# A change to a kernel

A Trainium2 kernel in raw Bass. Each change is traced through the code before it is run; then its result is given, and at the end why.

## The inputs

From the reference program:

~~~python
D_MODEL = 1024
BATCH = 1
SEQ = 1024
DEPTH = 1
D_MIX = D_MODEL
D_SGU = D_MIX // 2
SGU_HEADS = 8
SGU_HEAD_DIM = D_SGU // SGU_HEADS
SGU_CHUNK = 128
D_GLA = D_MIX - D_SGU
GLA_HEADS = 4
GLA_DK = D_GLA // 2
GLA_HEAD_K = GLA_DK // GLA_HEADS
GLA_HEAD_V = D_GLA // GLA_HEADS
GLA_GATE_RANK = 16
GLA_TAU = 16.0
GLA_CHUNK = 64
D_IN = 2 * D_SGU + 2 * GLA_DK + 2 * D_GLA + GLA_GATE_RANK
N_EXPERTS = 32
TOP_K = 4
D_EXPERT = D_MODEL
SWIGLU_LIMIT = 7.0
SWIGLU_ALPHA = 1.702
MOE_BLOCK = 128
EPS = 1e-6
kernel_name = "hybrid_sgu_gla_moe_block"
_drawn_inputs = setup_inputs
def setup_inputs(seed: int = 0) -> dict:
    key = jax.random.key(seed)
    ks = jax.random.split(key, 26)
    f32 = jnp.float32
    L = DEPTH
    def nrm(k, shape, scale):
        return jax.random.normal(k, shape, f32) * scale
    def gain(k, shape):
        return 1.0 + 0.05 * jax.random.normal(k, shape, f32)
    return {
        "x": jax.random.normal(ks[0], (BATCH, SEQ, D_MODEL), f32),
        "c": jax.random.normal(ks[1], (BATCH, D_MODEL), f32),
        "w_ada": nrm(ks[2], (L, D_MODEL, 6 * D_MODEL), 0.5 * D_MODEL ** -0.5),
        "b_ada": nrm(ks[3], (L, 6 * D_MODEL), 0.02),
        "g_pre_mix": gain(ks[4], (L, D_MODEL)),
        "w_in": nrm(ks[5], (L, D_MODEL, D_IN), D_MODEL ** -0.5),
        "g_sgu_v": gain(ks[6], (L, D_SGU)),
        "w_s": nrm(ks[7], (L, SGU_HEADS, SGU_CHUNK, SGU_CHUNK), SGU_CHUNK ** -0.5),
        "b_s": gain(ks[8], (L, SGU_HEADS, SGU_CHUNK)),
        "w_gk2": nrm(ks[9], (L, GLA_GATE_RANK, GLA_DK), GLA_GATE_RANK ** -0.5),
        "b_gk": nrm(ks[10], (L, GLA_DK), 0.1),
        "g_gla_out": gain(ks[11], (L, GLA_HEAD_V)),
        "w_out": nrm(ks[12], (L, D_MIX, D_MODEL), D_MIX ** -0.5),
        "g_post_mix": gain(ks[13], (L, D_MODEL)),
        "g_pre_ffn": gain(ks[14], (L, D_MODEL)),
        "w_router": nrm(ks[15], (L, D_MODEL, N_EXPERTS), D_MODEL ** -0.5),
        "b_router": nrm(ks[16], (L, N_EXPERTS), 0.01),
        "w_gate": nrm(ks[17], (L, N_EXPERTS, D_MODEL, D_EXPERT), D_MODEL ** -0.5),
        "b_gate": nrm(ks[18], (L, N_EXPERTS, D_EXPERT), 0.01),
        "w_up": nrm(ks[19], (L, N_EXPERTS, D_MODEL, D_EXPERT), D_MODEL ** -0.5),
        "b_up": nrm(ks[20], (L, N_EXPERTS, D_EXPERT), 0.01),
        "w_down": nrm(ks[21], (L, N_EXPERTS, D_EXPERT, D_MODEL), D_EXPERT ** -0.5),
        "b_down": nrm(ks[22], (L, N_EXPERTS, D_MODEL), 0.01),
        "g_post_ffn": gain(ks[23], (L, D_MODEL)),
    }
def setup_inputs(seed=0):
    import zlib
    import numpy as np
    out = dict(_drawn_inputs(seed))
    spreads = {}
    factors = {'g_sgu_v': 3.391,
     'b_s': 2.865,
     'b_gk': 2.676,
     'g_gla_out': 2.751,
     'b_router': 2.708,
     'b_gate': 8.0,
     'b_up': 8.0,
     'b_down': 8.0,
     'g_post_ffn': 4.039}
    for name, (base, spread) in spreads.items():
        noise = np.random.default_rng([zlib.crc32(name.encode()), seed]).standard_normal(out[name].shape)
        drawn = base * np.exp(spread * noise) if base else spread * noise
        out[name] = __import__('jax').numpy.asarray(drawn.astype(out[name].dtype))
    for name, factor in factors.items():
        out[name] = (out[name] * factor).astype(out[name].dtype)
    return out
~~~

## The kernel

This version passes the check below. Parts that the changes do not touch are left out, as marked.

~~~python
from contextlib import ExitStack
import concourse.bass as bass
from concourse import mybir
F32 = mybir.dt.float32
I32 = mybir.dt.int32
U32 = mybir.dt.uint32
ALU = mybir.AluOpType
ACT = mybir.ActivationFunctionType
AX_X = mybir.AxisListType.X
P = 128
D = 1024
KD = D // P
T = 1024
NT = T // P
DS = 512
SH, SHD = 8, 64
GH, GV = 4, 128
DK = 64
CH = 64
RANK = 16
DIN = 2576
E = 32
TOPK = 4
BLK = 3
CAP = BLK * P
NCHUNK = -(-T // CAP)
COLS = NCHUNK * BLK
TPITCH = 512
NCOL = (E + 1) * COLS
EMPTY = 1 << 20
NOVER = (NCHUNK - 1) * E
WIDTHS = [w for w in range(64, 320, 32) if w < CAP] + [CAP]
NS = 4
LIMIT = 7.0
ALPHA = 1.702
EPS = 1e-6
SPARE = KD * DIN
class Chain:
    def __init__(self, eng, sem):
        self.eng, self.sem, self.n = eng, sem, 0
    def restart(self):
        self.eng.sem_clear(self.sem)
        self.n = 0
    def settle(self):
        self.n += 1
        self.eng.sem_inc(self.sem, 1)
        self.eng.wait_ge(self.sem, self.n)
    def link(self, ins):
        self.n += 1
        ins.then_inc(self.sem, 1)
        self.eng.wait_ge(self.sem, self.n)
def hybrid_block(nc, a, out):
    ctx = ExitStack()
    with ctx:
        def sb(name, shape, dt=F32):
            return ctx.enter_context(nc.sbuf_tensor(name, shape, dt))
        def sem(name):
            return ctx.enter_context(nc.semaphore(name))
        def dram(name, shape, dt=F32):
            return nc.dram_tensor(name, shape, dt, kind="Internal").ap()
# ... lines 61 to 65 left out
        W = sb("W", [P, 6 * 4096])
        WO = sb("WO", [P, 8192])
        BIG = sb("BIG", [P, 6144])
# ... lines 69 to 71 left out
        def spare(*shape):
# ... lines 73 to 77 left out
            assert lo + size <= 6 * 4096
            v = W[:, lo:lo + size]
            if len(shape) == 2:
                v = v.rearrange("p (a b) -> p a b", a=shape[0])
# ... lines 82 to 85 left out
        w_out = WO[:, :].rearrange("p (k n) -> p k n", k=KD)
        xg = WO[:, 0:BLK * D].rearrange("p (b d) -> p b d", b=BLK)
        xT = WO[:, BLK * D:2 * BLK * D].rearrange("p (k n) -> p k n", k=KD)
        g_sb = WO[:, 6144:6144 + 2 * CAP].rearrange("p (a n) -> p a n", a=2)
# ... lines 90 to 127 left out
        br = sb("br", [P, E])
        ident = sb("ident", [P, P])
        ones = sb("ones", [P, P])
        before = sb("before", [P, P])
# ... lines 132 to 165 left out
        slot = sb("slot", [P, TOPK], I32)
        sslot = sb("sslot", [P, TOPK], I32)
        probs = sb("probs", [P, NT, TOPK])
        wden = sb("wden", [P, NT, E])
        pcur = sb("pcur", [P, TOPK])
        pcur4 = sb("pcur4", [P, NS * TOPK])
        bgT = sb("bgT", [P, E, KD])
        buT = sb("buT", [P, E, KD])
        bcur = sb("bcur", [P, 2, KD])
        sidx = sb("sidx", [P, NCOL], I32)
        scol = sb("scol", [P, BLK], I32)
        scur = sb("scur", [P, BLK], I32)
        gcur = sb("gcur", [P, BLK], I32)
        cnti = sb("cnti", [1, E + 1], I32)
        overn = sb("overn", [1, NOVER], I32)
        overo = sb("overo", [1, NOVER], I32)
        overf = osq[0:1, 0:3 * NOVER].rearrange("p (a n) -> p a n", a=3)
        overt = sb("overt", [1, 1], I32)
        ps = [ctx.enter_context(nc.psum_tensor(f"ps{i}", [P, 512], F32)) for i in range(8)]
        T0, T1, R0, R1, QK, ZB, SG, OB = ps
        TD = ps[4:8]
        c_in = sem("c_in")
        c2_in = sem("c2_in")
        x_loaded = sem("x_loaded")
        wout_in = sem("wout_in")
        h_stored = sem("h_stored")
        n2_stored = sem("n2_stored")
        pool_c = sem("pool_c")
        dve_c = sem("dve_c")
        sp_c = sem("sp_c")
        act_c = sem("act_c")
        const_ready = sem("const_ready")
        silu_ready = sem("silu_ready")
        ada_read = sem("ada_read")
        acc_ready = sem("acc_ready")
        sums_done = sem("sums_done")
        ada_evac = sem("ada_evac")
        gate2_ready = sem("gate2_ready")
        gate2_stored = sem("gate2_stored")
        rows_in = sem("rows_in")
        wst_done = sem("wst_done")
        wst_evac = sem("wst_evac")
        wst_masked = sem("wst_masked")
# ... lines 209 to 267 left out
        psum_init = sem("psum_init")
        xgt_done = sem("xgt_done")
        xTa = sem("xTa")
        xTd = sem("xTd")
        gup_done = sem("gup_done")
        gup_free = sem("gup_free")
        g_ready = sem("g_ready")
        sig_ready = sem("sig_ready")
        hid_ready = sem("hid_ready")
        down_done = sem("down_done")
        yo_ready = sem("yo_ready")
        yo_free = sem("yo_free")
        moe_done = sem("moe_done")
        bd_in = sem("bd_in")
        wcur_ready = sem("wcur_ready")
# ... lines 283 to 294 left out
        piece_in = [sem(f"piece_in{s}") for s in range(6)]
# ... lines 296 to 303 left out
        N_CONST = 14
        MODS = (1, 0, 2, 3, 4, 5)
        ADA = [(m, half) for m in MODS for half in (0, 1)]
        EARLY = 4
        MOD_BANKS = (R0, R1, (R0, R1), SG, R0, R1)
        def x_rows(t):
            return a["x"][0, bass.ds(t * P, P), :]
        def xrow(t):
            return xh[:, bass.ds(t % 3, 1), :].rearrange("p a d -> p (a d)")
        def rowbuf(t, j):
            return rows[:, bass.ds(t % 2, 1), j, :].rearrange("p a n -> p (a n)")
        def stage4(i):
            lo = i * 6144
            return W[:, lo:lo + 4096], W[:, lo + 4096:lo + 5120], W[:, lo + 5120:lo + 6144]
# ... lines 318 to 322 left out
        def bias_banks(i):
            return ((R0, R1), (T0, T1))[i % 2]
        def bcast_row(src, n):
            return src.rearrange("(o n) -> o n", o=1).broadcast_to((P, n))
        def overflow(eng, body):
            over = eng.value_load(overt[0:1, 0:1], min_val=0, max_val=NOVER)
            with eng.If(over > 0):
                with eng.Fori(0, NOVER) as j:
                    left = eng.value_load(overn[0:1, bass.ds(j, 1)], min_val=-T, max_val=T)
                    nth = eng.value_load(overo[0:1, bass.ds(j, 1)], min_val=0, max_val=NOVER)
                    with eng.If(left > 0):
                        body(j % E, j // E + 1, nth, left)
        block = ctx.enter_context(nc.Block())
        @block.sync
        def _(sp):
            def load_ada(n):
                m, half = ADA[n]
                if n >= 2:
                    sp.wait_ge(ada_read, n - 1)
                sp.dma_start(ada[n % 2], a["w_ada"][0].rearrange("(p k) n -> p k n", k=KD)[
                                 :, half * (KD // 2):(half + 1) * (KD // 2), m * D:(m + 1) * D]).then_inc(ada_in[n % 2], 16)
            def column(src):
                return src.rearrange("(p k) -> p k", k=KD)
# ... lines 346 to 368 left out
            for j, (lo, hi) in enumerate(((0, D), (D, DIN))):
                sp.dma_start(w_in[:, :, lo:hi], w_in_v[:, :, lo:hi]).then_inc(win_in[j], 16)
            sp.wait_ge(wst_evac, 2)
            for t in (1, 2):
# ... lines 373 to 383 left out
            def store(t):
                ch.restart()
                sp.wait_ge(h_ready, t + 1)
                ch.settle()
                sp.dma_start(h_dram[bass.ds(t * P, P), :], xrow(t)).then_inc(h_stored, 16)
                sp.wait_ge(n2_ready, t + 1)
                sp.dma_start(n2_dram[bass.ds(t * P, P), :], hn[:]).then_inc(n2_stored, 16)
                sp.wait_ge(n2_stored, t * 16 + 16)
                sp.sem_inc(hn_free, 1)
# ... lines 393 to 402 left out
            def load_expert(e, n):
                gate, up, down = (a[w][0, bass.ds(e, 1), :, :] for w in ("w_gate", "w_up", "w_down"))
                for s in range(6):
                    if n is not None:
                        if s < 2:
                            sp.wait_ge(gup_done, n * KD - 4)
                        elif s < 4:
                            sp.wait_ge(gup_done, n * KD)
                        else:
                            sp.wait_ge(down_done, n * BLK)
                    elif s == 5:
# ... lines 414 to 416 left out
                    if s < 4:
                        src = (gate if s % 2 == 0 else up).rearrange("e (p k) f -> p (e k) f", k=KD)[
                            :, :, (s // 2) * 512:(s // 2) * 512 + 512]
                        dst = pieces[s].rearrange("p (k f) -> p k f", k=KD)
                    else:
                        src = down.rearrange("e (k p) d -> p (e k) d", p=P)[:, (s - 4) * 4:(s - 4) * 4 + 4, :]
                        dst = pieces[s].rearrange("p (k f) -> p k f", k=4)
                    sp.dma_start(dst, src).then_inc(piece_in[s], 16)
            sp.wait_ge(glow_done, NT)
            load_expert(0, None)
            sp.wait_ge(gate2_stored, 16)
            for dst, src in ((gate2, bcast_row(gate2_dram[0], D)),
                             (bdown, a["b_down"][0])):
                sp.dma_start(dst, src).then_inc(g2_in, 16)
            with sp.Fori(1, E) as e:
                load_expert(e, e)
            sp.wait_ge(cnt_ready, 1)
            overflow(sp, lambda e, c, nth, left: load_expert(e, nth + E))
            sp.wait_ge(moe_done, 1)
            def load_y(t, i):
                yb, hb, _ = stage4(i)
                sp.dma_start(yb, y_dram.rearrange("(t k) d -> t (k d)", k=TOPK)[bass.ds(t * P, P), :]
                             ).then_inc(y_in[i], 16)
                sp.dma_start(hb, h_dram[bass.ds(t * P, P), :]).then_inc(hb_in[i], 16)
            def store_out(j, i):
                sp.wait_ge(o_ready[i], j + 1)
                sp.dma_start(out[0, (j * NS + i) * P:(j * NS + i + 1) * P, :], stage4(i)[2]).then_inc(out_stored[i], 16)
            for i in range(NS):
                load_y(i, i)
                sp.sem_inc(oslot_free[i], 1)
            for j in range(NT // NS):
                for i in range(NS):
# ... lines 449 to 451 left out
                for i in range(NS):
                    sp.wait_ge(out_stored[i], (j + 1) * 16)
                    sp.sem_inc(oslot_free[i], 1)
        @block.gpsimd
        def _(pool):
            ch = Chain(pool, pool_c)
            link = ch.link
            g = nc.gpsimd
            link(g.memset(ident[:], 0.0))
            link(g.affine_select(out=ident[:], in_=ident[:], compare_op=ALU.not_equal, fill=1.0, base=0,
                                 pattern=[[-1, P]], channel_multiplier=1))
            link(g.memset(ones[:], 1.0))
# ... lines 464 to 479 left out
            link(g.memset(sidx[:], EMPTY))
            pool.sem_inc(slot_free, 1)
            pool.sem_inc(const_ready, 1)
            slots = slot_dram.rearrange("(p c) o -> p (c o)", p=P)[:, 0:NCOL]
            g.dma_start(slots, sidx[:]).then_inc(prefill_in, 16)
            pool.wait_ge(wst_evac, 1)
            g.affine_select(out=wsT, in_=wsT, compare_op=ALU.is_ge, fill=0.0, base=0,
                            pattern=[[0, SH], [1, P]], channel_multiplier=-1).then_inc(wst_masked, 1)
            pool.wait_ge(prefill_in, 16)
            with pool.Fori(0, NT) as t:
                ch.restart()
                pool.wait_ge(slot_ready, t + 1)
                ch.settle()
                link(g.tensor_copy(sslot[:], slot[:]))
                for k in range(TOPK):
                    g.indirect_dma_start(out=slot_dram[:, :], out_offset=bass.IndirectOffsetOnAxis(ap=sslot[:, k:k + 1], axis=0),
                                         in_=vcur[:, k:k + 1], in_offset=None,
                                         bounds_check=P * TPITCH - 1, oob_is_err=False).then_inc(scattered[k], 16)
                for k in range(TOPK):
                    pool.wait_ge(scattered[k], t * 16 + 16)
                pool.sem_inc(slot_free, 1)
            g.dma_start(sidx[:], slots).then_inc(table_in, 16)
            pool.wait_ge(gidx_ready, 1)
            pool.wait_ge(cnt_ready, 1)
            pool.wait_ge(n2_stored, 16 * NT)
            pool.wait_ge(mix_done, NT)
            def gather(col):
                link(g.tensor_copy(gcur[:], gidx[:, bass.ds(col, BLK)]))
                for b in range(BLK):
                    g.indirect_dma_start(out=xg[:, b, :], out_offset=None, in_=n2_dram[:, :],
                                         in_offset=bass.IndirectOffsetOnAxis(ap=gcur[:, b:b + 1], axis=0),
                                         bounds_check=T - 1, oob_is_err=False).then_inc(xg_in[b], 16)
            def scatter(col, m):
                link(g.tensor_copy(scol[:], sidx[:, bass.ds(col, BLK)]))
                pool.wait_ge(yo_ready, m * BLK + (BLK + 1))
                ch.settle()
                link(g.tensor_copy(scur[:], scol[:]))
                for b in range(BLK):
                    g.indirect_dma_start(out=y_dram[:, :], out_offset=bass.IndirectOffsetOnAxis(ap=scur[:, b:b + 1], axis=0),
                                         in_=yo[:, b, :], in_offset=None,
                                         bounds_check=T * TOPK - 1, oob_is_err=False).then_inc(y_stored[b], 16)
                for b in range(BLK):
                    pool.wait_ge(y_stored[b], m * 16 + 16)
                pool.sem_inc(yo_free, 1)
            ch.restart()
            link(g.memset(xg, 0.0))
            gather(0)
            pool.sem_inc(yo_free, 1)
            with pool.Fori(0, E) as e:
                ch.restart()
                pool.wait_ge(xgt_done, e * (2 * BLK) + 2 * BLK)
                for b in range(BLK):
                    pool.wait_ge(xg_in[b], e * 16 + 16)
                ch.settle()
                gather(e * COLS + COLS)
                scatter(e * COLS, e)
            def again(e, c, nth, left):
                ch.restart()
                pool.wait_ge(xgt_done, nth * (2 * BLK) + (E + 1) * 2 * BLK)
                for b in range(BLK):
                    pool.wait_ge(xg_in[b], nth * 16 + (E + 1) * 16)
                ch.settle()
                gather(e * COLS + c * BLK)
                scatter(e * COLS + c * BLK, nth + E)
            overflow(pool, again)
            for b in range(BLK):
                pool.wait_ge(xg_in[b], 16 * (E + 1))
            pool.sem_inc(moe_done, 1)
        @block.tensor
        def _(pe):
            mm, tr = nc.tensor.matmul, nc.tensor.transpose
            def four(bank, src, k0=0):
                for k in range(4):
                    last = tr(bank[:, k * P:(k + 1) * P], src(k0 + k), ident[:])
                return last
            def by_k(buf):
                v = buf.rearrange("p (q k) -> p k q", k=KD)
                return lambda k: v[:, k, :]
            def modulation(o):
                pe.wait_ge(acc_ready, o + 1)
                part = acc[:, o % 2, :]
                if MODS[o] == 2:
                    pe.wait_ge(ada_evac, 2)
                    for c, bank in ((0, R0), (1, R1)):
                        last = mm(bank[:, :], ones[:], part[:, c * 512:(c + 1) * 512], start=True, stop=True)
                else:
                    if o > 3:
                        pe.wait_ge(ada_evac, 3)
                    columns = part.rearrange("p (q j) -> p j q", j=KD)
                    for j in range(KD):
                        last = mm(MOD_BANKS[o][:, j:j + 1], columns[:, j, :], ones[:, 0:1], start=True, stop=True)
                last.then_inc(sums_done, 1)
            def project_rows(bank, lo, done, n=None):
                for k in range(KD):
                    if n is not None and k % 4 == 0:
                        pe.wait_ge(nT_ready, n + k // 4)
                    last = mm(bank[:, :], nT[:, k, :], w_in[:, k, lo:lo + 512], start=(k == 0), stop=(k == KD - 1))
                last.then_inc(done, 1)
            def project_T():
                for j in range(4):
                    for k in range(KD):
                        last = mm(QK[:, j * P:(j + 1) * P], w_in[:, k, D + j * P:D + (j + 1) * P], nT[:, k, :],
                                  start=(k == 0), stop=(k == KD - 1))
                last.then_inc(qk_done, 1)
                for k in range(KD):
                    last = mm(ZB[0:RANK, 0:P], w_in[:, k, DIN - RANK:DIN], nT[:, k, :], start=(k == 0), stop=(k == KD - 1))
                last.then_inc(glow_done, 1)
            def transpose_x(t):
                pe.wait_ge(xn_ready, t + 1)
                four(T0, by_k(xn[:]))
                four(T1, by_k(xn[:]), 4).then_inc(xt_done, 1)
# ... lines 591 to 594 left out
            pe.wait_ge(wst_evac, 1)
            tr(T0[:, 0:SH], xn[0:SH, 0:P], ident[0:SH, 0:SH])
            tr(T0[:, 16:18], xn[0:2, P:2 * P], ident[0:2, 0:2])
            for k in range(KD):
                tr(T0[:, 64 + k * E:64 + (k + 1) * E], cat[0:E, k * P:(k + 1) * P], ident[0:E, 0:E])
            for k in range(KD):
                last = tr(T1[:, 64 + k * E:64 + (k + 1) * E], xh[0:E, 1, k * P:(k + 1) * P], ident[0:E, 0:E])
            last.then_inc(wst_done, 1)
            modulation(0)
# ... lines 604 to 621 left out
            def tile(t, back, ahead):
                def value(h):
                    return rows[:, bass.ds(t % 2, 1), 2, h * GV:(h + 1) * GV].rearrange("p a n -> p (a n)")
# ... lines 625 to 627 left out
                for j in range(2):
                    last = mm(ZB[:, P + j * P:P + (j + 1) * P], wgk[:, j * P:(j + 1) * P], glT[:], start=True, stop=True)
                last.then_inc(z_done, 1)
                if ahead:
# ... lines 632 to 640 left out
                for j in range(2):
                    last = tr(T0[:, j * P:(j + 1) * P], kdT[:, j, :], ident[:])
                last.then_inc(kdt_done, 1)
                for h in range(GH):
                    last = mm(OB[:, h * P:(h + 1) * P], ks[:, h // 2, :], qz[:, h % 2, h // 2, :], start=True, stop=True)
                last.then_inc(s_done, 1)
                if ahead:
                    pe.wait_ge(gu_ready, t + 2)
                pe.wait_ge(vh_ready, t + 1)
                for h in range(SH):
                    last = mm(SG[:, h * SHD:(h + 1) * SHD], wsT[:, h, :],
                              rows[:, bass.ds(t % 2, 1), 1, h * SHD:(h + 1) * SHD].rearrange("p a n -> p (a n)"),
                              start=True, stop=True)
                last.then_inc(sgu_done, 1)
                pe.wait_ge(kdz_ready, t + 1)
                for c, bank in ((0, T1), (1, ZB)):
                    for h in range(GH):
                        last = mm(bank[:, h * P:(h + 1) * P], kdz[:, c, (h // 2) * P:(h // 2 + 1) * P],
                                  value(h), start=True, stop=True)
                last.then_inc(ds_done, 1)
                if ahead:
# ... lines 662 to 666 left out
                for h in range(GH):
                    mm(QK[:, h * GV:(h + 1) * GV], Sm[:, h, :], value(h), start=True, stop=False, skip_group_check=True)
                    for c in range(2):
                        last = mm(QK[c * CH:(c + 1) * CH, h * GV:(h + 1) * GV], qz[:, h % 2, h // 2, c * CH:(c + 1) * CH],
                                  state[:, c, h // 2, :], start=False, stop=(c == 1), skip_group_check=True)
                last.then_inc(o_done, 1)
                if ahead:
# ... lines 674 to 683 left out
                for k0, ready in ((0, None), (4, catTa)):
                    for j, bank in ((0, R0), (1, R1)):
# ... lines 686 to 689 left out
                        for k in range(k0, k0 + 4):
                            last = mm(bank[:, :], catT[:, k, :], w_out[:, k, j * 512:(j + 1) * 512],
                                      start=(k == 0), stop=(k == KD - 1), skip_group_check=True)
                last.then_inc(mix_done, 1)
                if ahead:
                    pe.wait_ge(st0_ready, t + 1)
                    project_T()
            def transpose_n2(t):
                pe.wait_ge(n2_ready, t + 1)
                four(T0, by_k(hn[:]))
                four(T1, by_k(hn[:]), 4).then_inc(n2t_done, 1)
            def logits(t):
                pe.wait_ge(n2T_ready, t * 2 + 2)
                for k in range(KD):
                    last = mm(ZB[:, 0:E], catT[:, k, :], wr[:, k, :], start=(k == 0), stop=(k == KD - 1))
                last.then_inc(lg_done, 1)
            def ranks(t):
                pe.wait_ge(chosen_ready, t + 1)
                mm(OB[:, 0:E], before[:], chosen[:], start=True, stop=False)
                mm(OB[:, 0:E], ones[:], csum[:], start=False, stop=True).then_inc(cum_done, 1)
            tile(0, False, 2)
            with pe.Fori(1, NT - 2) as t:
                tile(t, True, 2)
            tile(NT - 2, True, 1)
            tile(NT - 1, True, 0)
            transpose_n2(NT - 1)
            pe.wait_ge(st0_ready, NT)
            logits(NT - 1)
            ranks(NT - 1)
            pe.wait_ge(slot_ready, NT)
            mm(OB[:, 0:E], ones[:], csum[:], start=True, stop=True).then_inc(cnt_done, 1)
            def transpose_rows(m, cnt):
                for b in range(BLK):
                    if b == 2:
                        pe.wait_ge(xTa, m * BLK + 1)
                        pe.wait_ge(xTd, m * BLK + 1)
                    def full():
                        pe.wait_ge(xg_in[b], m * 16 + 16)
                        for half in range(2):
                            four(TD[(2 * b + half) % 4], by_k(xg[:, b, :]), 4 * half).then_inc(xgt_done, 1)
                    if b == 0:
                        full()
                    else:
                        with pe.If(cnt > b * P):
                            full()
                        with pe.Else():
                            for half in range(2):
                                mm(TD[(2 * b + half) % 4][:, 0:64], ident[:], ident[:, 0:64], start=True, stop=True
                                   ).then_inc(xgt_done, 1)
            def gate_up(m, width):
                for f in range(KD):
                    s = f // 4 * 2
                    if f % 4 == 0:
                        pe.wait_ge(piece_in[s], m * 16 + 16)
                        pe.wait_ge(piece_in[s + 1], m * 16 + 16)
                    pe.wait_ge(gup_free, m * KD + (f + 1))
                    for piece, bank in ((pieces[s], ps[f % 2]), (pieces[s + 1], ps[2 + f % 2])):
                        w = piece.rearrange("p (k f) -> p k f", k=KD)
                        for k in range(KD):
                            last = mm(bank[:, 0:width], w[:, k, (f % 4) * P:(f % 4 + 1) * P], xT[:, k, 0:width],
                                      start=(k == 0), stop=(k == KD - 1))
                    last.then_inc(gup_done, 1)
            def gate_up_by_count(m, cnt, widths=WIDTHS):
                if len(widths) == 1:
                    gate_up(m, widths[0])
                else:
                    mid = len(widths) // 2
                    with pe.If(cnt <= widths[mid - 1]):
                        gate_up_by_count(m, cnt, widths[:mid])
                    with pe.Else():
                        gate_up_by_count(m, cnt, widths[mid:])
            def down(m, cnt):
                for b in range(BLK):
                    lo, hi = (TD[2], TD[3]) if b % 2 == 0 else (TD[0], TD[1])
                    if b == 0:
                        pe.wait_ge(piece_in[4], m * 16 + 16)
                        pe.wait_ge(piece_in[5], m * 16 + 16)
                    if b < 2:
                        pe.wait_ge(xTa, m * BLK + (BLK + min(b + 2, BLK)))
                        pe.wait_ge(xTd, m * BLK + (BLK + min(b + 2, BLK)))
                    def full():
                        if b == 2:
                            pe.wait_ge(yo_ready, m * BLK + 2)
                        for t in range(KD):
                            if b == 0:
                                pe.wait_ge(hid_ready, m * KD + (t + 1))
                            w = pieces[4 + t // 4].rearrange("p (k f) -> p k f", k=4)
                            for j, bank in ((0, lo), (1, hi)):
                                last = mm(bank[:, :], hT[:, t, b * P:(b + 1) * P], w[:, t % 4, j * 512:(j + 1) * 512],
                                          start=(t == 0), stop=(t == KD - 1))
                        last.then_inc(down_done, 1)
                    if b == 0:
                        full()
                    else:
                        with pe.If(cnt > b * P):
                            full()
                        with pe.Else():
                            mm(ps[0][:, 0:64], ident[:], ident[:, 0:64], start=True, stop=True).then_inc(down_done, 1)
            def one_pass(m, cnt, following):
                pe.wait_ge(xTa, m * BLK + BLK)
                pe.wait_ge(xTd, m * BLK + BLK)
                gate_up_by_count(m, cnt)
                pe.wait_ge(yo_ready, m * BLK + 1)
                transpose_rows(m + 1, following)
                down(m, cnt)
            pe.wait_ge(cnt_ready, 1)
            pe.wait_ge(psum_init, 1)
            transpose_rows(0, pe.value_load(cnti[0:1, 0:1], min_val=0, max_val=T))
            with pe.Fori(0, E) as e:
                cnt = pe.value_load(cnti[0:1, bass.ds(e, 1)], min_val=0, max_val=T)
                following = pe.value_load(cnti[0:1, bass.ds(e + 1, 1)], min_val=0, max_val=T)
                one_pass(e, cnt, following)
            def again(e, c, nth, left):
                pe.wait_ge(yo_ready, nth * BLK + (E * BLK + 1))
                transpose_rows(nth + (E + 1), left)
                pe.wait_ge(xTa, nth * BLK + (E + 2) * BLK)
                pe.wait_ge(xTd, nth * BLK + (E + 2) * BLK)
                gate_up_by_count(nth + E, left)
                down(nth + E, left)
            overflow(pe, again)
            pe.wait_ge(g2_in, 32)
            with pe.Fori(0, NT // NS) as j:
                pe.wait_ge(wcur_ready, j + 1)
                for i in range(NS):
                    last = tr(T0[0:E, i * P:(i + 1) * P], wcur[:, i * E:(i + 1) * E], ident[:])
                last.then_inc(wdt_done, 1)
                pe.wait_ge(wdT_ready, j + 1)
                for i in range(NS):
                    if i >= 2:
                        pe.wait_ge(bias_read, j * NS + (i - 1))
                    for c, bank in enumerate(bias_banks(i)):
                        last = mm(bank[:, :], wdT[:, i * P:(i + 1) * P], bdown[:, c * 512:(c + 1) * 512], start=True, stop=True)
                    last.then_inc(bias_done, 1)
        @block.scalar
        def _(act):
            ch = Chain(act, act_c)
            link = ch.link
            A = nc.scalar.activation
            def root(dst, src, n, done):
                A(dst, src, ACT.Sqrt, bias=eps[:, 0:1], scale=1.0 / n).then_inc(done, 1)
            def x_stats(t):
                act.wait_ge(x_loaded, t * 16 + 16)
                act.wait_ge(xt_done, t)
                link(A(xn[:], xrow(t), ACT.Square, accum_out=xs[:, 0:1]))
                root(xs[:, 1:2], xs[:, 0:1], D, xstat)
            def gelu_uv(t, u, v):
                act.wait_ge(u_done, t + 1)
                A(rowbuf(t, 0), u[:, :], ACT.Gelu_apprx_tanh).then_inc(gu_ready, 1)
                act.wait_ge(v_done, t + 1)
                A(rowbuf(t, 1), v[:, :], ACT.Gelu_apprx_tanh).then_inc(gv_ready, 1)
            def v_root(t):
                act.wait_ge(vsum_ready, t + 1)
                root(vs[:, 1, :], vs[:, 0, :], SHD, vrstd_ready)
            def copy_value(t, bank):
                act.wait_ge(vv_done, t + 1)
                A(rowbuf(t, 2), bank[:, :], ACT.Copy).then_inc(vv_ready, 1)
            def silu_r(t, bank):
                act.wait_ge(r_done, t + 1)
                A(rowbuf(t, 3), bank[:, :], ACT.Silu).then_inc(sr_ready, 1)
            def copy_glow(t):
                act.wait_ge(glow_done, t + 1)
                A(glT[:], ZB[0:RANK, 0:P], ACT.Copy).then_inc(gl_ready, 1)
            act.sem_inc(yo_ready, 1)
            act.wait_ge(c_in, 16)
            A(siluc[:], ccol[:], ACT.Silu).then_inc(silu_ready, 1)
            act.wait_ge(const_ready, 1)
            act.wait_ge(x_loaded, 16)
            act.wait_ge(wst_evac, 2)
            link(A(xn[:], xrow(0), ACT.Square, accum_out=xs[:, 0:1]))
            root(xs[:, 1:2], xs[:, 0:1], D, xstat)
            gelu_uv(0, OB, T1)
            v_root(0)
            x_stats(1)
            copy_value(0, OB)
            silu_r(0, T1)
            copy_glow(0)
            def tile(t, back, ahead):
                ch.restart()
                act.wait_ge(z_ready, t + 1)
                link(A(az, zb, ACT.Abs))
                link(A(az, az, ACT.Exp, scale=-1.0))
                A(az, az, ACT.Ln, bias=1.0).then_inc(lnz_ready, 1)
                act.wait_ge(bc_ready, t + 1)
                A(eb[:], bc[:], ACT.Exp, scale=1.0 / 16)
# ... lines 874 to 902 left out
            def exps(t):
                act.wait_ge(dif_ready, t + 1)
                A(ex4[:], dif4[:], ACT.Exp, accum_out=exsum[:, 0:1]).then_inc(ex_ready, 1)
            tile(0, False, 2)
            with act.Fori(1, NT - 2) as t:
                tile(t, True, 2)
            tile(NT - 2, True, 1)
            tile(NT - 1, True, 0)
            exps(NT - 1)
            def fills(m):
                for b in range(BLK):
                    act.wait_ge(xgt_done, m * (2 * BLK) + (2 * b + 1))
                    for k in range(4):
                        last = A(xT[:, k, b * P:(b + 1) * P], TD[2 * b % 4][:, k * P:(k + 1) * P], ACT.Identity,
                                 bias=B2[:, k:k + 1], scale=A2[:, k:k + 1])
                    last.then_inc(xTa, 1)
            def sigmoids(m):
                for f in range(KD):
                    act.wait_ge(g_ready, m * KD + (f + 1))
                    A(s_sb[:, f % 2, :], g_sb[:, f % 2, :], ACT.Sigmoid, scale=ALPHA).then_inc(sig_ready, 1)
            def down_rows(m):
                act.wait_ge(yo_free, m + 1)
                for b in range(BLK):
                    lo, hi = (TD[2], TD[3]) if b % 2 == 0 else (TD[0], TD[1])
                    act.wait_ge(down_done, m * BLK + (b + 1))
                    A(yo[:, b, 0:512], lo[:, :], ACT.Copy)
                    A(yo[:, b, 512:D], hi[:, :], ACT.Copy).then_inc(yo_ready, 1)
            act.wait_ge(cnt_ready, 1)
            act.wait_ge(psum_init, 1)
            fills(0)
            with act.Fori(0, E) as e:
                sigmoids(e)
                fills(e + 1)
                down_rows(e)
            def again(e, c, nth, left):
                fills(nth + (E + 1))
                sigmoids(nth + E)
                down_rows(nth + E)
            overflow(act, again)
            act.wait_ge(g2_in, 32)
            with act.Fori(0, NT // NS) as j:
                ch.restart()
                for i in range(NS):
                    act.wait_ge(f_ready, j * NS + (i + 1))
                    link(A(junk4, stage4(i)[0][:, 0:D], ACT.Square, accum_out=os_[:, 0, i:i + 1]))
                    root(os_[:, 1, i:i + 1], os_[:, 0, i:i + 1], D, fstat)
        @block.vector
        def _(dve):
            ch = Chain(dve, dve_c)
            link = ch.link
            v = nc.vector
            def b3(src, n):
                return src.unsqueeze(2).broadcast_to((P, src.shape[1], n))
            def inverse(dst):
                link(v.reciprocal(dst, dst))
            def normed_x(t):
                dve.wait_ge(xstat, t + 1)
                inverse(xs[:, 1:2])
                v.tensor_scalar(xn[:], xrow(t), xs[:, 1:2], None, ALU.mult).then_inc(xn_ready, 1)
            def modulate(dst, A_, B_, done):
                for k in range(KD):
                    bank = (T0, T1)[k // 4]
                    last = v.tensor_scalar(dst[:, k, :], bank[:, (k % 4) * P:(k % 4 + 1) * P], A_[:, k:k + 1], B_[:, k:k + 1],
                                           ALU.mult, ALU.add)
                    if k % 4 == 3:
                        last.then_inc(done, 1)
            def next_nT(t):
                dve.wait_ge(xt_done, t + 1)
                modulate(nT, A1, B1, nT_ready)
            def v_squares(t):
                dve.wait_ge(gv_ready, t + 1)
                link(v.tensor_tensor(vsq, rowbuf(t, 1), rowbuf(t, 1), ALU.mult))
                v.tensor_reduce(vs[:, 0, :], vsq.rearrange("p (h d) -> p h d", h=SH), AX_X, ALU.add).then_inc(vsum_ready, 1)
            def v_norm(t):
                dve.wait_ge(vrstd_ready, t + 1)
                inverse(vs[:, 1, :])
                r = rowbuf(t, 1)
                r3 = r.rearrange("p (h d) -> p h d", h=SH)
                link(v.tensor_tensor(r3, r3, b3(vs[:, 1, :], SHD), ALU.mult))
                v.tensor_tensor(r, r, gv_row[:], ALU.mult).then_inc(vh_ready, 1)
            def decay_state(src, dst, bank, at):
                for h in range(GH):
                    lo, j = (h % 2) * DK, h // 2
                    last = v.scalar_tensor_tensor(out=state[lo:lo + DK, dst, j, :], in0=state[lo:lo + DK, src, j, :],
                                                  scalar=eb[lo:lo + DK, j, at:at + 1], in1=bank[lo:lo + DK, h * P:(h + 1) * P],
                                                  op0=ALU.mult, op1=ALU.add)
                return last
            def accumulate(o):
# ... lines 991 to 993 left out
                for k in range(KD):
# ... lines 995 to 1000 left out
                    if k == KD // 2:
                        dve.sem_inc(ada_read, 1)
                        dve.wait_ge(ada_in[1], 16 * (o + 1))
                    link(v.scalar_tensor_tensor(out=part, in0=row, scalar=siluc[:, k:k + 1], in1=part,
                                                op0=ALU.mult, op1=ALU.add))
                dve.sem_inc(ada_read, 1)
                dve.sem_inc(acc_ready, 1)
            def finish_modulation(o):
                m = MODS[o]
                dve.wait_ge(sums_done, o + 1)
                if m == 2:
                    dve.wait_ge(rows_in, 32)
                    for c, bank in ((0, R0), (1, R1)):
                        link(v.tensor_tensor(gate1[:, c * 512:(c + 1) * 512], bank[:, :], gate1[:, c * 512:(c + 1) * 512], ALU.add))
                    dve.sem_inc(ada_evac, 1)
                    link(v.tensor_tensor(gate1[:], gate1[:], gprow, ALU.mult))
                    return
                dst = mods[:, m, :]
                link(v.tensor_tensor(dst, MOD_BANKS[o][:, 0:KD], badac[:, m, :], ALU.add))
                dve.sem_inc(ada_evac, 1)
                if m in (1, 4):
                    link(v.scalar_tensor_tensor(out=dst, in0=dst, scalar=1.0, in1=gcol[:, m // 4, :], op0=ALU.add, op1=ALU.mult))
                if m == 5:
                    link(v.tensor_tensor(dst, dst, gcol[:, 2, :], ALU.mult))
                    dve.sem_inc(gate2_ready, 1)
            dve.wait_ge(silu_ready, 1)
            accumulate(0)
# ... lines 1028 to 1121 left out
            def normed_h(t):
                dve.wait_ge(hstat, t + 1)
                inverse(ms[:, 5:6])
                dve.wait_ge(hn_free, t + 1)
                v.tensor_scalar(hn[:], xrow(t), ms[:, 5:6], None, ALU.mult).then_inc(n2_ready, 1)
            def n2_columns(t):
                dve.wait_ge(n2t_done, t + 1)
                modulate(catT, A2, B2, n2T_ready)
            def read_logits(t):
                dve.wait_ge(lg_done, t + 1)
                link(v.tensor_tensor(lg[:], ZB[:, 0:E], br[:], ALU.add))
            def choose(t):
                link(v.max(top8[:], lg[:]))
                link(v.max_index(ti8[:], top8[:], lg[:]))
                link(v.tensor_copy(tif[:], ti8[:, 0:TOPK]))
                link(v.tensor_tensor(oneh[:], iotaE[:].unsqueeze(1).broadcast_to((P, TOPK, E)), b3(tif[:], E), ALU.is_equal))
                v.tensor_reduce(chosen[:], oneh[:].rearrange("p k e -> p e k"), AX_X, ALU.add).then_inc(chosen_ready, 1)
                v.tensor_scalar(dif4[:], top8[:, 0:TOPK], top8[:, 0:1], None, ALU.subtract).then_inc(dif_ready, 1)
            def weigh(t):
                dve.wait_ge(ex_ready, t + 1)
                link(v.reciprocal(exsum[:, 1:2], exsum[:, 0:1]))
                pr = probs[:, bass.ds(t, 1), :].rearrange("p a k -> p (a k)")
                link(v.tensor_scalar(pcur[:], ex4[:], exsum[:, 1:2], None, ALU.mult))
                v.tensor_copy(pr, pcur[:])
                link(v.tensor_tensor(tmpk[:], oneh[:], b3(pcur[:], E), ALU.mult))
                link(v.tensor_reduce(wden[:, bass.ds(t, 1), :].rearrange("p a e -> p (a e)"),
                                     tmpk[:].rearrange("p k e -> p e k"), AX_X, ALU.add))
# ... lines 1149 to 1192 left out
            def fills(m):
                for b in range(BLK):
                    dve.wait_ge(xgt_done, m * (2 * BLK) + (2 * b + 2))
                    for k in range(4, KD):
                        last = v.tensor_scalar(xT[:, k, b * P:(b + 1) * P], TD[(2 * b + 1) % 4][:, (k - 4) * P:(k - 3) * P],
                                               A2[:, k:k + 1], B2[:, k:k + 1], ALU.mult, ALU.add)
                    last.then_inc(xTd, 1)
            def hidden(m, e):
                ch.restart()
                link(v.tensor_copy(bcur[:, 0, :], bgT[:, bass.ds(e, 1), :].rearrange("p a k -> p (a k)")))
                link(v.tensor_copy(bcur[:, 1, :], buT[:, bass.ds(e, 1), :].rearrange("p a k -> p (a k)")))
                def finish(f):
                    dve.wait_ge(sig_ready, m * KD + (f + 1))
                    link(v.tensor_tensor(g_sb[:, f % 2, :], g_sb[:, f % 2, :], s_sb[:, f % 2, :], ALU.mult))
                    v.scalar_tensor_tensor(out=hT[:, f, :], in0=u_sb[:, f % 2, :], scalar=1.0 - LIMIT, in1=g_sb[:, f % 2, :],
                                           op0=ALU.max, op1=ALU.mult).then_inc(hid_ready, 1)
                for f in range(KD):
# ... lines 1210 to 1212 left out
                    v.tensor_scalar(g_sb[:, f % 2, :], ps[f % 2][:, 0:CAP], bcur[:, 0, f:f + 1], LIMIT,
                                    ALU.add, ALU.min).then_inc(g_ready, 1)
                    v.tensor_scalar(u_sb[:, f % 2, :], ps[2 + f % 2][:, 0:CAP], bcur[:, 1, f:f + 1], LIMIT + 1.0,
                                    ALU.add, ALU.min).then_inc(gup_free, 1)
                    if f:
                        finish(f - 1)
# ... lines 1219 to 1222 left out
            with dve.Fori(0, E) as e:
                hidden(e, e)
                fills(e + 1)
            def again(e, c, nth, left):
                fills(nth + (E + 1))
                hidden(nth + E, e)
# ... lines 1229 to 1247 left out
            def finish(j, i):
                yb, hb, ob = stage4(i)
                dve.wait_ge(fstat, j * NS + (i + 1))
                inverse(os_[:, 1, i:i + 1])
                dve.wait_ge(hb_in[i], j * 16 + 16)
                link(v.scalar_tensor_tensor(out=yb[:, 0:D], in0=yb[:, 0:D], scalar=os_[:, 1, i:i + 1], in1=gate2,
                                            op0=ALU.mult, op1=ALU.mult))
                dve.wait_ge(oslot_free[i], j + 1)
                v.tensor_tensor(ob, yb[:, 0:D], hb, ALU.add).then_inc(o_ready[i], 1)
# ... lines 1257 to 1267 left out
def kernel(**inputs):
# ... lines 1269 to 1273 left out
    for name in inputs:
        array = np.ascontiguousarray(inputs[name])
        arrays["in_" + name] = array
        aps[name] = nc.dram_tensor("in_" + name, array.shape, mybir.dt.from_np(array.dtype), kind="ExternalInput").ap()
    out = nc.dram_tensor("out_h", (1, T, D), F32, kind="ExternalOutput").ap()
# ... lines 1279 to 1281 left out
~~~

## The check

Each version is built for the chip and then run in the instruction-level simulator with its race detector on. The run must end, and the outputs must be finite and agree with the reference within bounds. A version can fail by a data race, a semaphore race, a deadlock, NaN or inf, wrong values, a read of memory that it has not written, or a refusal by the build. The simulator fills memory that was never written with NaN and refuses most reads of bytes that still belong to an earlier tile.

## Change 1, to the kernel above

~~~diff
--- before.py
+++ after.py
@@ -184,6 +184,7 @@
         ps = [ctx.enter_context(nc.psum_tensor(f"ps{i}", [P, 512], F32)) for i in range(8)]
         T0, T1, R0, R1, QK, ZB, SG, OB = ps
         TD = ps[4:8]
+        DOWN_BANKS = ((ps[1], ps[3]), (ps[6], ps[7]), (ps[4], ps[5]))
         c_in = sem("c_in")
         c2_in = sem("c2_in")
         x_loaded = sem("x_loaded")
@@ -511,7 +512,7 @@
                                          bounds_check=T - 1, oob_is_err=False).then_inc(xg_in[b], 16)
             def scatter(col, m):
                 link(g.tensor_copy(scol[:], sidx[:, bass.ds(col, BLK)]))
-                pool.wait_ge(yo_ready, m * BLK + (BLK + 1))
+                pool.wait_ge(yo_ready, m * BLK + 2 * BLK)
                 ch.settle()
                 link(g.tensor_copy(scur[:], scol[:]))
                 for b in range(BLK):
@@ -521,18 +522,22 @@
                 for b in range(BLK):
                     pool.wait_ge(y_stored[b], m * 16 + 16)
                 pool.sem_inc(yo_free, 1)
-            ch.restart()
-            link(g.memset(xg, 0.0))
-            gather(0)
-            pool.sem_inc(yo_free, 1)
-            with pool.Fori(0, E) as e:
-                ch.restart()
+            def gather_next(e):
                 pool.wait_ge(xgt_done, e * (2 * BLK) + 2 * BLK)
                 for b in range(BLK):
                     pool.wait_ge(xg_in[b], e * 16 + 16)
                 ch.settle()
                 gather(e * COLS + COLS)
-                scatter(e * COLS, e)
+            ch.restart()
+            link(g.memset(xg, 0.0))
+            gather(0)
+            pool.sem_inc(yo_free, 1)
+            gather_next(0)
+            with pool.Fori(1, E) as e:
+                ch.restart()
+                gather_next(e)
+                scatter(e * COLS - COLS, e - 1)
+            scatter((E - 1) * COLS, E - 1)
             def again(e, c, nth, left):
                 ch.restart()
                 pool.wait_ge(xgt_done, nth * (2 * BLK) + (E + 1) * 2 * BLK)
@@ -719,11 +724,12 @@
             pe.wait_ge(slot_ready, NT)
             mm(OB[:, 0:E], ones[:], csum[:], start=True, stop=True).then_inc(cnt_done, 1)
             def transpose_rows(m, cnt):
+                pe.wait_ge(gup_free, m * KD + 1)
                 for b in range(BLK):
-                    if b == 2:
-                        pe.wait_ge(xTa, m * BLK + 1)
-                        pe.wait_ge(xTd, m * BLK + 1)
                     def full():
+                        if b == 2:
+                            pe.wait_ge(xTa, m * BLK + 1)
+                            pe.wait_ge(xTd, m * BLK + 1)
                         pe.wait_ge(xg_in[b], m * 16 + 16)
                         for half in range(2):
                             four(TD[(2 * b + half) % 4], by_k(xg[:, b, :]), 4 * half).then_inc(xgt_done, 1)
@@ -734,8 +740,7 @@
                             full()
                         with pe.Else():
                             for half in range(2):
-                                mm(TD[(2 * b + half) % 4][:, 0:64], ident[:], ident[:, 0:64], start=True, stop=True
-                                   ).then_inc(xgt_done, 1)
+                                mm(ps[0][:, 0:64], ident[:], ident[:, 0:64], start=True, stop=True).then_inc(xgt_done, 1)
             def gate_up(m, width):
                 for f in range(KD):
                     s = f // 4 * 2
@@ -743,6 +748,8 @@
                         pe.wait_ge(piece_in[s], m * 16 + 16)
                         pe.wait_ge(piece_in[s + 1], m * 16 + 16)
                     pe.wait_ge(gup_free, m * KD + (f + 1))
+                    if f == 1:
+                        pe.wait_ge(yo_ready, m * BLK + 1)
                     for piece, bank in ((pieces[s], ps[f % 2]), (pieces[s + 1], ps[2 + f % 2])):
                         w = piece.rearrange("p (k f) -> p k f", k=KD)
                         for k in range(KD):
@@ -759,22 +766,19 @@
                     with pe.Else():
                         gate_up_by_count(m, cnt, widths[mid:])
             def down(m, cnt):
+                pe.wait_ge(piece_in[4], m * 16 + 16)
+                pe.wait_ge(piece_in[5], m * 16 + 16)
+                pe.wait_ge(gup_free, m * KD + (KD + 2))
                 for b in range(BLK):
-                    lo, hi = (TD[2], TD[3]) if b % 2 == 0 else (TD[0], TD[1])
-                    if b == 0:
-                        pe.wait_ge(piece_in[4], m * 16 + 16)
-                        pe.wait_ge(piece_in[5], m * 16 + 16)
-                    if b < 2:
-                        pe.wait_ge(xTa, m * BLK + (BLK + min(b + 2, BLK)))
-                        pe.wait_ge(xTd, m * BLK + (BLK + min(b + 2, BLK)))
                     def full():
-                        if b == 2:
-                            pe.wait_ge(yo_ready, m * BLK + 2)
+                        if b:
+                            pe.wait_ge(xTa, m * BLK + (BLK + b + 1))
+                            pe.wait_ge(xTd, m * BLK + (BLK + b + 1))
                         for t in range(KD):
                             if b == 0:
                                 pe.wait_ge(hid_ready, m * KD + (t + 1))
                             w = pieces[4 + t // 4].rearrange("p (k f) -> p k f", k=4)
-                            for j, bank in ((0, lo), (1, hi)):
+                            for j, bank in enumerate(DOWN_BANKS[b]):
                                 last = mm(bank[:, :], hT[:, t, b * P:(b + 1) * P], w[:, t % 4, j * 512:(j + 1) * 512],
                                           start=(t == 0), stop=(t == KD - 1))
                         last.then_inc(down_done, 1)
@@ -789,7 +793,7 @@
                 pe.wait_ge(xTa, m * BLK + BLK)
                 pe.wait_ge(xTd, m * BLK + BLK)
                 gate_up_by_count(m, cnt)
-                pe.wait_ge(yo_ready, m * BLK + 1)
+                pe.wait_ge(yo_ready, m * BLK + BLK)
                 transpose_rows(m + 1, following)
                 down(m, cnt)
             pe.wait_ge(cnt_ready, 1)
@@ -800,7 +804,7 @@
                 following = pe.value_load(cnti[0:1, bass.ds(e + 1, 1)], min_val=0, max_val=T)
                 one_pass(e, cnt, following)
             def again(e, c, nth, left):
-                pe.wait_ge(yo_ready, nth * BLK + (E * BLK + 1))
+                pe.wait_ge(yo_ready, nth * BLK + (E * BLK + BLK))
                 transpose_rows(nth + (E + 1), left)
                 pe.wait_ge(xTa, nth * BLK + (E + 2) * BLK)
                 pe.wait_ge(xTd, nth * BLK + (E + 2) * BLK)
@@ -849,7 +853,7 @@
             def copy_glow(t):
                 act.wait_ge(glow_done, t + 1)
                 A(glT[:], ZB[0:RANK, 0:P], ACT.Copy).then_inc(gl_ready, 1)
-            act.sem_inc(yo_ready, 1)
+            act.sem_inc(yo_ready, BLK)
             act.wait_ge(c_in, 16)
             A(siluc[:], ccol[:], ACT.Silu).then_inc(silu_ready, 1)
             act.wait_ge(const_ready, 1)
@@ -923,7 +927,7 @@
             def down_rows(m):
                 act.wait_ge(yo_free, m + 1)
                 for b in range(BLK):
-                    lo, hi = (TD[2], TD[3]) if b % 2 == 0 else (TD[0], TD[1])
+                    lo, hi = DOWN_BANKS[b]
                     act.wait_ge(down_done, m * BLK + (b + 1))
                     A(yo[:, b, 0:512], lo[:, :], ACT.Copy)
                     A(yo[:, b, 512:D], hi[:, :], ACT.Copy).then_inc(yo_ready, 1)
~~~

### Trace

1. The diff, hunk by hunk.
 - `DOWN_BANKS`: b=0 uses ps1/ps3, b=1 ps6/ps7, b=2 ps4/ps5.
 - Pool `scatter`: the `yo_ready` threshold becomes m*3+6.
 - Pool loop: `gather_next(0)` is peeled, the loop runs e=1..31 with `scatter` of e-1, and `scatter` of 31 follows.
 - `transpose_rows`: a new `gup_free` wait, the b==2 `xTa`/`xTd` waits move into `full()`, and the dummy matmul goes to ps0.
 - `gate_up`: f==1 waits on `yo_ready`.
 - `down`: `piece_in` and `gup_free` waits come first, the `xTa`/`xTd` waits move into `full()` for b>0, and the `yo_ready` wait goes.
 - `one_pass` and PE `again`: the `yo_ready` thresholds rise by 2.
 - ACT: the initial `yo_ready` increment becomes 3, and `down_rows` reads `DOWN_BANKS`.

2. `yo_ready` counts. ACT gives 3 at the start and 3 per expert, so after `down_rows(m)` the value is 3m+6. `scatter` waits m*3+6, which is all of expert m. `one_pass(m)` waits 3m+3, all of expert m-1; at m=0 that is 3 and is met at once. `gate_up` at f=1 waits 3m+1, the b=0 rows of expert m-1, before ps1/ps3 are overwritten. At m=31 the two waits are 94 and 96. The counts agree.

3. Pool loop. `gather(0)` and `gather_next(0)` bring `xg_in` to 32. Trip e=1 waits `xgt_done` 12 and `xg_in` 32, gathers expert 2, then scatters expert 0 with `yo_ready` 6 and `y_stored` 16. Trip 16 waits `xgt_done` 102 and scatters expert 15. Trip 31 gathers column 32*COLS and scatters 30; the tail scatters 31. NCOL covers column 32. The chain restarts each trip, and the tail continues from the loop's closing count, which equals the semaphore. `gcur` is rewritten only after the `xg_in` waits and `scur` only after `y_stored`. These accesses are ordered.

4. Is there a cycle on the main path? `down_rows(m)` needs `yo_free` m+1, so `scatter(m-1)`. That sits in trip m after `gather_next(m)`, which needs the transposes of m, issued in `one_pass(m-1)`. `transpose_rows(m+1)` needs `gather_next(m)`, which follows `scatter(m-2)` and so `down_rows(m-2)`. Every dependency points backward, so no cycle exists here.

5. `gup_free`. The initial credit is not printed. Two alternating banks and the wait m*8+f+1 fit a credit of 2: f then needs the read of f-2. On that basis `transpose_rows(m+1)` waits 8m+9, the read of f=6 from ps0/ps2, so the dummy write into ps0 is safe. `down(m)` waits 8m+10, all eight reads, so ps1/ps3 are free for b=0. Both are reachable in `one_pass`, because `gate_up(m)` precedes them. The prologue wait of 1 is met by the credit.

6. The same wait in the overflow path. `again` calls `transpose_rows(nth + (E + 1), left)` before `gate_up_by_count(nth + E, left)`. At nth=0 the wait is 33*8+1 = 265, while 32 experts give 2+256 = 258. Nothing can supply the rest, since the next `gate_up` is behind this wait. The path hangs whenever it runs.

7. Does it run? `overn` must be positive, so some expert needs more than CAP=384 of 1024 tokens. The mean is 1024*4/32 = 128. `w_router` gives logits of about unit spread. The common shift through `w_ada` (0.5*D^-0.5 times silu of c, rms about 0.6) offsets an expert's logit by about 0.3. The selection threshold is near 1.27; 384 tokens needs an offset near 0.93, about three spreads. One of 32 experts reaching it has a chance of a few percent. The `b_router` factor leaves spread 0.027. The hang is real but probably not met with these inputs.

8. PE writes against readers. Transposes use ps4/ps5, ps6/ps7, ps4/ps5. The b==2 full transpose waits for the b=0 fills. Full `down` b=1 waits for the b=1 fills before ps6/ps7, and b=2 for the b=2 fills before ps4/ps5. `transpose_rows(m+1)` follows `yo_ready` 3m+3, so the `down_rows(m-1)` reads are over. No PE write meets a reader inside the loop.

9. Are stale values harmful? A skipped block makes `fills` read older finite bank contents. With cnt<=128 the width is at most 128, and with cnt<=256 at most 256, so `gate_up` does not consume the skipped columns. `hidden` reads stale ps1/ps3 columns that now hold down rows; they are finite, and the resulting hidden columns belong to EMPTY rows that `scatter` drops. No NaN and no wrong value arises.

10. The waits removed from skipped blocks. Formerly `if b < 2:` ran outside `full()`, so `down_done` for b=0 and b=1 implied the fills of blocks 1 and 2 were over on both engines. Now, with cnt<=128, b=1 and b=2 run only `mm(ps[0][:, 0:64], ...).then_inc(down_done, 1)`. ACT then executes `A(yo[:, b, 512:D], hi[:, :], ACT.Copy)` with hi = ps7 at b=1 and ps5 at b=2. DVE's `fills(m+1)` reads `TD[(2 * b + 1) % 4]`, which is ps5, ps7, ps5. Does anything order them? ACT waits only on `down_done` and `yo_free`. PE's last wait on DVE is `hid_ready` 8m+8, issued before DVE enters `fills`. `xTd` is waited on by nobody here until `one_pass(m+1)`. Nothing orders the two engines on ps7 or ps5.

11. Can they meet in time? After the last `hid_ready`, DVE runs twelve PSUM operations of 128 columns, about 0.26 us each by the Trainium skill's VectorE page, so ps7 is read from about 1.0 to 2.1 us and ps5 from about 2.1 to 3.1 us. PE still has the last b=0 matmuls to run. ACT then takes about 0.57 us per 512-column copy: ps1, ps3, ps6, then ps7 near 2.1 us, ps4, then ps5 near 3.3 us. The windows sit side by side, with nothing to hold them apart. The Trainium skill's PSUM page states that a ScalarE read and a VectorE read in one bank and quadrant collide, return wrong data and raise an error. With a mean of 128 tokens, about half the experts take this path.

12. The tail after the experts. The b=0 rows of expert 31 are now read by ACT from ps1/ps3. The bias phase writes `((R0, R1), (T0, T1))`, that is ps2/ps3 and ps0/ps1. Before that write PE waits on `g2_in`, `wcur_ready`, `wdt`-related `wdT_ready`, and none of them is an ACT signal. Outside the overflow path no printed PE wait covers `yo_ready` 97. Formerly only DVE read those banks, and the DVE signals covered it. The DVE lines before `wcur_ready` are left out; if they first wait for `y_in`, the chain `yo_ready`, scatter, `moe_done`, load orders it. Otherwise ps3 is an ACT read against a PE write with no order. The printed lines show no ordering.

13. Weighing. The overflow hang is certain on its path, but the path is unlikely. The unordered ACT and DVE reads of ps7/ps5 occur on common counts, and the tail read of ps3 against the bias matmul is unordered on the printed lines. What remains uncertain is whether the detector reports read against read, and what the hidden DVE lines wait for. The forecast is a data race of the PSUM bank kind, with a pass a serious alternative.

Verdict before the run: it fails with a data race (chance of passing: 42 in 100).

### Result

The version failed with a data race.

~~~text
PsumBankConflict: PSUM bank conflict (core 0): Activation READ(ps7) and the earlier DVE READ(ps7) both use PSUM bank 7, partitions 0-31, and nothing orders them: the earlier instruction is DVE instruction #778 and engine Activation is only synchronized with DVE instructions through #770.
Prior Instruction I-6712 : DVE TensorScalarPtr out=[dt.float32@WO_set+5888:[[8192, 128], [1, 128]]] in=[dt.float32@ps7_set+384:[[512, 128], [1, 128]], dt.float32@mods_set+39:[[48, 128], [1, 1]], dt.float32@mods_set+31:[[48, 128], [1, 1]]] op0=AluOpType.mult reverse0=False op1=AluOpType.add reverse1=False apply_transpose=False is_tensor_scalar_addr=False is_scalar_tensor_tensor=False is_tensor_tensor_scan=False negate_second_output=False  update:S[xTd]++1
Current Instruction I-5547 : ACT Activation out=[dt.float32@BIG_set+1536:[[6144, 128], [1, 512]]] in=[dt.float32@ps7_set:[[512, 128], [1, 512]], 0, 1, 0] func=ActivationFunctionType.Copy  update:S[yo_ready]++1
~~~

## Trying a fix

Step 10 found it. DVE #778 is the `xTd` update of `fills`, block 1, on `ps7`; I-5547 is the block-1 copy in `down_rows`. The `xTa`/`xTd` waits must run for skipped blocks too. Steps 6 and 12 name two further gaps, mended as well.

~~~diff
--- before.py
+++ after.py
@@ -725,5 +725,4 @@
             mm(OB[:, 0:E], ones[:], csum[:], start=True, stop=True).then_inc(cnt_done, 1)
             def transpose_rows(m, cnt):
-                pe.wait_ge(gup_free, m * KD + 1)
                 for b in range(BLK):
                     def full():
@@ -771,8 +770,8 @@
                 pe.wait_ge(gup_free, m * KD + (KD + 2))
                 for b in range(BLK):
+                    if b:
+                        pe.wait_ge(xTa, m * BLK + (BLK + b + 1))
+                        pe.wait_ge(xTd, m * BLK + (BLK + b + 1))
                     def full():
-                        if b:
-                            pe.wait_ge(xTa, m * BLK + (BLK + b + 1))
-                            pe.wait_ge(xTd, m * BLK + (BLK + b + 1))
                         for t in range(KD):
                             if b == 0:
@@ -795,8 +794,10 @@
                 gate_up_by_count(m, cnt)
                 pe.wait_ge(yo_ready, m * BLK + BLK)
+                pe.wait_ge(gup_free, m * KD + (KD + 1))
                 transpose_rows(m + 1, following)
                 down(m, cnt)
             pe.wait_ge(cnt_ready, 1)
             pe.wait_ge(psum_init, 1)
+            pe.wait_ge(gup_free, 1)
             transpose_rows(0, pe.value_load(cnti[0:1, 0:1], min_val=0, max_val=T))
             with pe.Fori(0, E) as e:
@@ -811,5 +812,7 @@
                 gate_up_by_count(nth + E, left)
                 down(nth + E, left)
+                pe.wait_ge(yo_ready, nth * BLK + (E + 2) * BLK)
             overflow(pe, again)
+            pe.wait_ge(yo_ready, E * BLK + BLK)
             pe.wait_ge(g2_in, 32)
             with pe.Fori(0, NT // NS) as j:
~~~

With both waits outside `full()`, `down_done` for blocks 1 and 2 follows the DVE reads of `ps7` and `ps5`. `fills(m + 1)` needs only transposes issued before `down(m)`, so no cycle arises. The tail waits are reachable: 99 after expert 31, and nth*3+102 after an overflow pass. Moving the `gup_free` wait keeps 8m+9 on the main path and frees the overflow path. The left-out DVE lines could still hide a conflict on `ps1` or `ps3`. Chance of passing: 86 in 100.

The patched version passed the check.

The run confirms that the reported pair is ordered; the overflow lines, the tail waits and the moved `gup_free` wait were not tested alone, and the patched version was not run on a chip. It cures the fault. Skipped blocks give up the freedom to signal before the fills end, and PE waits for whole `down_rows` where the bias banks need only block 0. "needs only transposes" is false: DVE reaches `fills` after `hidden(m)`, and ACT after `sigmoids(m)`. Both need the `gate_up(m)` matmuls, which also precede `down(m)`, so there is still no cycle.

## Why change 1 failed

Of the other engines' work, a dummy block's `down_done` carries only what PE has waited for. Before the change, `if b < 2:` stood outside `full()` and asked `xTa` and `xTd` for 3m+5 and 3m+6, so even a skipped block's increment followed the fills. The check reports ScalarE and VectorE reads of one bank and quadrant when nothing orders them; by the Trainium skill's PSUM page such reads at the same time collide, mostly return wrong data and raise an error. A chip is harmed whenever they overlap; not run.

The trace in hindsight. Step 10 decided it.

Step 11 is false: "ACT then takes about 0.57 us" after PE, "ps7 near 2.1 us". ACT first runs its own `fills(e+1)`, twelve activations at about 0.25 us by the page that step 11 names, so about 3 us of earlier work was omitted and the adjacent windows are unsupported.

Step 10's "waited on by nobody here until `one_pass(m+1)`" misses the b==2 wait in `transpose_rows(m+1)`, 3m+4, met when `following` exceeds 256; it covers only block 0's fill.

The result settles that two reads are reported. Step 12 rested on left-out DVE lines; the patched version adds a `yo_ready` wait at 99 and one at the end of `again`, which order that tail whatever those lines hold. Step 6's hang (265 against 258, with step 5's guessed credit) is gone: the wait now stands in `one_pass`, where `gate_up` precedes it. Whether the overflow path ran is not shown; step 7 is a guess.

To carry over. When a wait moves into a conditional branch, check what the other branch's increment still proves to every engine waiting on that semaphore, including two readers of one PSUM bank.
